# A change to a kernel

A Trainium2 kernel in raw Bass. Each change is traced through the code before it is run; then its result is given, and at the end why.

## The inputs

From the reference program:

~~~python
D_MODEL = 1024
BATCH = 1
SEQ = 512
DEPTH = 2
HEAD_DIM = 64
ROPE_THETA = 10000.0
Q_BLOCK = 128
A_HEADS = 8
A_KV_HEADS = 2
A_WINDOW = 128
B_HEADS = 4
IDX_HEADS = 4
IDX_DIM = 64
IDX_TOPK_MAX = 256
IDX_W_SCALE = (IDX_HEADS * IDX_DIM) ** -0.5
C_HEADS = 4
C_NOPE = 64
C_ROPE = 32
C_V = 64
C_Q_RANK = 256
C_KV_RANK = 128
A_Q = A_HEADS * HEAD_DIM
A_KV = A_KV_HEADS * HEAD_DIM
B_Q = B_HEADS * HEAD_DIM
B_KV = HEAD_DIM
IDX_Q = IDX_HEADS * IDX_DIM
IN_SPLITS = (A_Q, A_KV, A_KV, B_Q, B_KV, B_KV, IDX_Q, IDX_DIM, IDX_HEADS, C_Q_RANK, C_KV_RANK, C_ROPE)
IN_COLS = A_Q + 2 * A_KV + B_Q + 2 * B_KV + IDX_Q + IDX_DIM + IDX_HEADS + C_Q_RANK + C_KV_RANK + C_ROPE
MIX_WIDTH = A_HEADS * HEAD_DIM + B_HEADS * HEAD_DIM + C_HEADS * C_V
N_EXPERTS = 16
N_GROUPS = 4
EXPERTS_PER_GROUP = N_EXPERTS // N_GROUPS
TOP_K = 2
D_EXPERT = 256
DEEPNORM_ALPHA = (2 * DEPTH) ** 0.25
DEEPNORM_BETA = (8 * DEPTH) ** -0.25
LN_EPS = 1e-5
RMS_EPS = 1e-6
N_A_LAYERS = DEPTH // 2
def setup_inputs(seed=0):
    out = dict(first_inputs(seed))
    for name, value in second_inputs(seed + 1).items():
        if name != "x":
            out[name + "_2"] = value
    return out
def setup_inputs(seed=0):
    import zlib
    import numpy as np
    out = dict(_drawn_inputs(seed))
    spreads = {}
    factors = {'attn_sinks': 6.903, 'c_q_norm_g': 8.0, 'c_kv_norm_g': 8.0}
    for name, (base, spread) in spreads.items():
        noise = np.random.default_rng([zlib.crc32(name.encode()), seed]).standard_normal(out[name].shape)
        drawn = base * np.exp(spread * noise) if base else spread * noise
        out[name] = __import__('jax').numpy.asarray(drawn.astype(out[name].dtype))
    for name, factor in factors.items():
        out[name] = (out[name] * factor).astype(out[name].dtype)
    return out
~~~

## The kernel

This version passes the check below. Parts that the changes do not touch are left out, as marked.

~~~python
from contextlib import ExitStack
import numpy as np
import concourse.bass as bass
from concourse import mybir
F32, F32R, I32 = mybir.dt.float32, mybir.dt.float32r, mybir.dt.int32
ALU = mybir.AluOpType
ACT = mybir.ActivationFunctionType
AX = mybir.AxisListType
P, T, D, L = 128, 512, 1024, 2
KD = D // P
NT = T // P
HD = 64
# ... lines 13 to 18 left out
GK = 11
# ... lines 20 to 33 left out
W_FULL, W_KR, W_VA, W_VB, W_UP, W_DOWN = KD * P, KD * 64, KD * P, KD * 68, 12 * P, GK * P
FIRST = [("head", 8), ("head", 9), ("head", 10), ("vb", 0), ("c", 0), ("c", 1), ("c", 2), ("kr", 0), ("va", 0), ("head", 4),
         ("head", 0), ("head", 1), ("head", 2), ("head", 3), ("head", 5), ("head", 6), ("head", 7), ("up", 0)]
F_SIZE = {"head": W_FULL, "c": W_FULL, "va": W_FULL, "vb": W_VB, "kr": W_KR, "up": W_UP}
# ... lines 38 to 41 left out
def build_program(nc, a, out):
    keys_dram = [nc.dram_tensor(f"keys_scratch_{n}", (P, KD * T), F32R, kind="Internal").ap() for n in ("hi", "lo")]
    with ExitStack() as ctx:
# ... lines 45 to 51 left out
        def flat(t):
            return t[:, :, :].rearrange("p k t -> p (k t)")
# ... lines 54 to 57 left out
        xs_hi = sb("xs_hi", [P, KD, T], F32R)
        at_xs_lo = cursor[0]
        xs_lo = sb("xs_lo", [P, KD, T], F32R)
# ... lines 61 to 67 left out
        sum1, sum2, sq = sb("sum1", [P, T]), sb("sum2", [P, T]), sb("squares", [P, 2, T])
        at_rstd = cursor[0]
        rstd = sb("rstd", [P, T])
        at_tmp = cursor[0]
        tmp = sb("tmp", [P, 2, T])
# ... lines 73 to 77 left out
        ngain = sb("ngain", [P, 13, KD])
# ... lines 79 to 86 left out
        nsink, cg, lng = sb("neg_sinks", [P, 8]), sb("c_gain", [P, 3]), sb("ln_gain", [P, 4, KD])
# ... lines 88 to 110 left out
        hs_hi, hs_lo = sb("h_hi", [P, GK, T], F32R), sb("h_lo", [P, GK, T], F32R)
# ... lines 112 to 147 left out
        u0, uw = sb("pool_u", [P, 16 + T]), sb("pool_sum", [P, 2, 16 + T])
# ... lines 149 to 161 left out
        w2_hi, w2_lo = sb("w_ahead_hi", [P, 2, W_FULL], F32R), sb("w_ahead_lo", [P, 2, W_FULL], F32R)
        FOUR_HI = [w2_hi[:, 0, :], w2_hi[:, 1, :], w_hi[:, 0, 0:W_FULL], w_hi[:, 1, 0:W_FULL]]
        FOUR_LO = [w2_lo[:, 0, :], w2_lo[:, 1, :], w_lo[:, 0, 0:W_FULL], w_lo[:, 1, 0:W_FULL]]
        FOUR_BANKS = (0, 1, 5, 6, 7, 4)
        AHEAD = [[F_SIZE[FIRST[q][0]] for q in range(4)], [W_FULL] * 4]
        ps = ctx.enter_context(nc.psum_tensor("ps", [P, 8, T], F32))
        STAT, RB, MB = 2, 3, 4
# ... lines 169 to 175 left out
        acc_free = [sem(f"acc_free{b}") for b in range(RING)]
        consts_made = sem("consts_made")
        tile_ready, xs_hi_done, xs_ready = sem("tile_ready"), sem("xs_hi_done"), sem("xs_ready")
        sq_ready, sq_used = sem("squares_ready"), sem("squares_used")
        x_new, x_landed = sem("x_new"), [sem(f"x_landed{s}") for s in range(2)]
# ... lines 181 to 212 left out
        hk_ready, hk_hi_done, hk_split = sem("hk_ready"), sem("hk_hi_done"), sem("hk_split")
        hk_stored, hk_landed, pos_landed = [sem(f"hk_stored{i}") for i in range(3)], sem("hk_landed"), sem("pos_landed")
        k_hi_done, k_ready = sem("k_hi_done"), sem("k_ready")
        tab_in, tab_done = sem("tab_in"), sem("tab_done")
        y_final, out_stored = sem("y_final"), sem("out_stored")
        JL, AL = N_JOBS // 2, N_ACC // 2
        SECOND = ["ffn0", "pool", "ffn1", "ffn2", "dilated", "ffn3"]
        PAIRS = {"f": 30, "p": 12, "d": 22}
        JS = {n: L * JL + sum(PAIRS[m[0]] for m in SECOND[:i]) for i, n in enumerate(SECOND)}
        AS = {n: L * AL + JS[n] - L * JL for n in SECOND}
        FILL = {"ffn0": 2 * L, "pool": 5, "pool_out": 6, "ffn1": 7, "ffn2": 8, "dilated": 9, "ffn3": 10}
        NORM = {n: 6 + i for i, n in enumerate(
# ... lines 225 to 231 stand in the diff
        COPIES = 12
        def batches():
            for qt in range(NT):
                k0 = max(qt - 1, 0)
                yield dict(sinks=True, tiles=slice(0, 4), at=qt * P, units=[
                    dict(q=heads[64 * h:64 * h + 64, t, qt * P:qt * P + P],
                         keys=[(heads[64 * h:64 * h + 64, 4, k0 * P:qt * P + P], 0)],
                         W=(qt - k0 + 1) * P, mask=mask_a[:, (0 if qt else P):2 * P], scale=0.125,
                         sink=4 * h + t, col=4 * h + t, o=P * t + 64 * h,
                         v=[va[:, b, 64 * h:64 * h + 64] for b in range(k0, qt + 1)]) for t in range(4) for h in range(2)])
            for qt in range(NT):
                yield dict(sinks=False, tiles=slice(6, 8), at=qt * P, units=[
                    dict(q=qc[0:96, h, qt * P:qt * P + P], keys=[(kc[0:96, h, 0:qt * P + P], 0)],
                         W=(qt + 1) * P, mask=mask_c[:, (3 - qt) * P:T], scale=96 ** -0.5, sink=None, col=h, o=64 * h,
                         v=[vc[:, b, 64 * h:64 * h + 64] for b in range(qt + 1)]) for h in range(4)])
            for qt in range(NT):
                yield dict(sinks=False, tiles=slice(4, 6), at=qt * P, units=[
                    dict(q=heads[64 * (h % 2):64 * (h % 2) + 64, 5 + h // 2, qt * P:qt * P + P],
                         keys=[(heads[64 * (h % 2):64 * (h % 2) + 64, 7, 0:qt * P + P], 0)],
                         W=(qt + 1) * P, mask=maskb[:, qt, 0:(qt + 1) * P], scale=0.125, sink=None, col=h, o=64 * h,
                         v=[vb[:, b, 0:64] for b in range(qt + 1)]) for h in range(4)])
        def units_d(e):
            for h in range(2):
                r = slice(64 * h, 64 * h + 64)
                for c in range(4):
                    cols = slice(c * P, c * P + P)
                    yield dict(q=[dq[r, g, cols] for g in range(3)],
                               keys=[(dq[r, 3, :], 0), (dq[r, 4, cols], T), (dq[r, 5, cols], T + P)],
                               W=T + 2 * P, mask=c, scale=0.125, sink=None,
                               v=[dv[:, b, 3 * P * e + g * P + 64 * h:3 * P * e + g * P + 64 * h + 64]
                                  for b, g in ((0, 0), (1, 0), (2, 0), (3, 0), (c, 1), (c, 2))],
# ... lines 263 to 268 stand in the diff
        UN = [dict(un, B=B, last=i == len(ba["units"]) - 1) for B, ba in enumerate(BA) for i, un in enumerate(ba["units"])]
        LAST = [n for n, un in enumerate(UN) if un["last"]]
# ... lines 271 to 273 left out
        KEY_TILES = [(0, 1, 2), (3, 4, 5), (6, 7)]
# ... lines 275 to 280 left out
        def _(sp):
            def load(jp, s, n, src):
                sp.wait_ge(w_split, 2 * jp + s + 1)
                sp.dma_start(stage[:, s, 0:n], src).then_inc(w_landed[s], 16)
            for s in range(2):
                half = slice(s * KD // 2, (s + 1) * KD // 2)
# ... lines 287 to 350 left out
            for name in SECOND:
                j = JS[name]
                if name[0] == "f":
                    n = int(name[3])
                    for g in range(2):
                        first = 1 if n + g == 0 else 0
                        with sp.Fori(first, GK) as i:
                            for s in range(2):
                                load(j + 15 * g + i, s, W_FULL, one(a["f_gu"], n * 44 + g * 22 + s + 2 * i))
                        with sp.Fori(0, 4) as i:
# ... lines 361 to 372 stand in the diff
                else:
                    def qk(p2, e):
                        with sp.Fori(0, 3) as i:
                            for s in range(2):
                                load(j + p2 * 9 + 6 * e + i, s, W_FULL, one(a["d_qk"], p2 * 12 + 6 * e + 2 * i + s))
# ... lines 378 to 391 left out
        def _(pool):
# ... lines 393 to 404 left out
            for l in range(L):
                ahead = 4 if l > 0 else 2
                pool.wait_ge(w_split, RING + 2 * l * JL + ahead)
                for i in range(ahead, 18):
                    jp, s_, n = l * JL + i // 2, i % 2, F_SIZE[FIRST[i][0]]
# ... lines 410 to 426 left out
                for st in range(STEPS):
                    pool.wait_ge(dn_hi, 2 * (l * STEPS + st) + 2)
                    nc.gpsimd.tensor_tensor(m_lo[5][:, :], dn_stage[1][:, :], m_hi[5][:, :].bitcast(F32), ALU.subtract).then_inc(dn_lo_pool, 1)
                add_up(l * 16 + 8, x)
            add_up(SQ["ffn0"])
# ... lines 432 to 434 left out
            for name in ("ffn0_out", "pool", "pool_out", "ffn1", "ffn1_out", "ffn2"):
# ... lines 436 to 444 stand in the diff
            hold(pool, acc_full, 2 * (AS["ffn2"] + 30))
            for t, d in ((ks_hi, keys_dram[0]), (ks_lo, keys_dram[1])):
                pool.dma_start(flat(t), d).then_inc(hk_landed, 16)
            add_up(SQ["dilated"])
            hold(pool, place_free, L + 3)
            pool.dma_start(flat(mask_d), a["mask_d"]).then_inc(mask_landed, 16)
# ... lines 451 to 453 left out
        def _(pe):
# ... lines 455 to 457 left out
                return pe.matmul(o, ll, rh, start=False, stop=stop)
# ... lines 459 to 468 stand in the diff
                                     xs_hi[:, k, :], xs_lo[:, k, :], k == 0, k == KD - 1)
                        if k == KD - 1:
                            last.then_inc(acc_full, 1)
            def first_four(jp, ap, fill, M3=P, meanwhile=None):
                pe.wait_ge(w_split, 2 * (jp + 1) + 2 + RING)
                for b in range(2):
                    pe.wait_ge(acc_free[b], ap + 1)
                for k in range(KD):
                    if k == KD - 1 and meanwhile is not None:
                        meanwhile()
                    pe.wait_ge(xs_ready, 8 * fill + k + 1)
# ... lines 480 to 485 left out
            def job(jp, s, ap, b, hi, lo, K=KD, M=P, waits=None, before=None, order=None, bank=None):
                begin(jp, s, ap, b)
                b = b if bank is None else bank
                for i, k in enumerate(order or range(K)):
                    if before is not None:
                        before(k)
                    if waits is not None:
                        pe.wait_ge(waits[0], waits[1] + k + 1)
                    last = three(ps[0:M, b, :], w_hi[:, s, k * M:k * M + M], w_lo[:, s, k * M:k * M + M],
                                 hi[:, k, :], lo[:, k, :], i == 0, i == K - 1)
                last.then_inc(acc_full, 1)
# ... lines 497 to 508 left out
            def norm_sums(n0, values=None):
                for m in (None, KD - 2, KD - 1):
                    if m is None:
                        pe.wait_ge(sq_used, n0 + KD)
                    else:
                        pe.wait_ge(sq_ready, n0 + m + 1)
                    for q in range(NT):
                        at = slice(q * P, q * P + P)
                        if values is not None:
                            pe.matmul(ps[:, STAT, 0:8], sum1[:, at] if m is None else values[:, m, at],
                                      pick[:, 8 * q + 32:8 * q + 40], start=m is None and q == 0, stop=False)
                        last = pe.matmul(ps[:, STAT, 0:8], sum2[:, at] if m is None else sq[:, m % 2, at],
                                         pick[:, 8 * q:8 * q + 8], start=m is None and q == 0 and values is None,
                                         stop=m == KD - 1 and q == NT - 1)
                    if m is not None:
                        last.then_inc(sq_used, 1)
# ... lines 525 to 531 left out
            def spread(n, banks):
                pe.wait_ge(rstd_ready, n + 1)
                for i, b in enumerate(banks):
                    for q in range(NT):
                        last = pe.matmul(ps[:, b, q * P:q * P + P],
                                         small[:, 4 * i + q:4 * i + q + 1].to_broadcast([P, P]), ident[:, :],
                                         start=True, stop=True)
                last.then_inc(rb_full, 1)
# ... lines 540 to 712 left out
            for l in range(L):
# ... lines 714 to 780 left out
                with_stats(l * 16, lambda m: job(j + 9 + m // 2, m % 2, c + 12 + (m + 1) // 2, 1 - m % 2, xs_hi, xs_lo,
                                                 before=mixed if m == 0 else None,
# ... lines 783 to 799 left out
                moe(l, c)
                keep_clock(4)
# ... lines 802 to 807 stand in the diff
                    job(j + 2, s, c, s, hi, lo, bank=FOUR_BANKS[4 + s])
                for s in range(2):
                    job(j + 3, s, c + 1, s, hi, lo)
            def dense(name):
                j, c, n = JS[name], AS[name], int(name[3])
                first_jobs(name, j, c)
                for g in range(2):
# ... lines 815 to 818 left out
                    if g == 0:
                        with pe.Fori(0, 4) as i:
                            for s in range(2):
                                job(j + 11 + i, s, c + 11 + i, s, hs_hi, hs_lo, K=GK, waits=h_tiles if s == 0 else None)
                with_stats(SQ[name + "_out"],
                           lambda m: job(j + 26 + m // 2, m % 2, c + 26 + m // 2, m % 2, hs_hi, hs_lo, K=GK,
                                         waits=h_tiles if m == 0 else None))
                keep_clock(3)
                spread(NORM[name + "_out"], [RB])
                keep_clock(5 if n < 3 else 0)
# ... lines 829 to 834 stand in the diff
                        job(j + 4 + g, s, c + 4 + g, s, po_hi[:, 2 * g:2 * g + 2, :], po_lo[:, 2 * g:2 * g + 2, :], K=2)
                with_stats(SQ["pool_out"], lambda m: job(j + 8 + m // 2, m % 2, c + 8 + m // 2, m % 2, xs_hi, xs_lo,
                                                         waits=(xs_ready, FILL["pool_out"] * 8) if m == 0 else None))
                keep_clock(3)
                spread(NORM["pool_out"], [RB])
                keep_clock(5)
            def dilated():
                j, c = JS["dilated"], AS["dilated"]
                def two_pairs(p2):
                    n_rope, n_unit, n_v = L * N_ROPE + p2 * 12, L * UNITS + p2 * 16, p2 * 6
                    for e in range(2):
                        jp, cp = j + p2 * 9 + 6 * e, c + p2 * 9 + 6 * e
                        if p2 + e > 0:
                            pe.wait_ge(o_split, p2 * 16 + 8 * e)
                        for i in range(6):
                            hi, lo = (xs_hi, xs_lo) if i < 3 else (ks_hi, ks_lo)
                            late = 1 if p2 + e == 0 and i in (2, 3) else 0
# ... lines 852 to 862 stand in the diff
                            if i >= 3:
                                pe.wait_ge(act_copied, L * COPIES + n_v + i - 2)
# ... lines 865 to 884 left out
        def _(act):
            copy = lambda o, i: nc.scalar.activation(o, i, ACT.Copy)
            def split(jp, s, n, free_at=None):
                act.wait_ge(w_landed[s], 16 * jp + 16)
                if free_at is not None:
                    act.wait_ge(acc_full, free_at)
                copy(w_hi[:, s, 0:n], stage[:, s, 0:n]).then_inc(w_hi_done, 1)
            def split_first(jp, q, n=W_FULL, free_at=None):
                act.wait_ge(w_landed[q % 2], 16 * (jp + q // 2) + 16)
                if free_at is not None:
                    act.wait_ge(acc_full, free_at)
                copy(FOUR_HI[q][:, 0:n], stage[:, q % 2, 0:n]).then_inc(w_hi_done, 1)
            def square(n, s, t):
                act.wait_ge(sq_used, n + 1)
                nc.scalar.activation(sq[:, s:s + 1, :], t, ACT.Square).then_inc(sq_ready, 1)
            def take_x(name):
                for m in range(KD):
                    act.wait_ge(x_new, X_NEW[name] + m + 1)
                    t, hi = x[:, m, :], xs_hi[:, m, :]
# ... lines 904 to 909 stand in the diff
                    act.wait_ge(tile_ready, 8 * f + m + 1)
                    for o in (x[:, m, :], xs_hi[:, m, :]):
                        last = nc.scalar.activation(o, norm_tile(m), ACT.Identity, bias=lng[:, g + 1, m:m + 1],
                                                    scale=lng[:, g, m:m + 1])
                    last.then_inc(xs_hi_done, 1)
            def last_layer_norm():
                f = 2 * L
# ... lines 917 to 927 stand in the diff
                    last = copy(rot[32 * h:32 * h + 32, b, :], ps[32 * (h ^ 1):32 * (h ^ 1) + 32, bank, :])
                last.then_inc(rot_ready, 1)
            def attend(l):
                c0, N = l * UNITS, len(UN)
                def exps(n):
# ... lines 933 to 938 left out
                    nc.scalar.activation(prob[:, b, 0:un["W"]], prob[:, b, 0:un["W"]], ACT.Exp, bias=nmax[:, B % 2, i:i + 1],
                                         scale=-1.0, accum_out=sums_a[:, B % 2, i:i + 1]).then_inc(p_exp, 1)
# ... lines 941 to 945 left out
                for n in range(N + 6):
                    if n + 2 < N:
                        exps(n + 2)
                    if n < N:
                        W = UN[n]["W"]
# ... lines 951 to 961 left out
            def attend_wide(U, c0, hi_of):
# ... lines 963 to 969 left out
                for n in range(N + 1):
# ... lines 971 to 976 left out
                    if n < N:
                        W = U[n]["W"]
# ... lines 979 to 990 left out
            def down_squares(n0, j1, c1, n_w, after, Y=y):
                with act.Fori(0, 3) as i:
                    for s in range(2):
                        split(j1 + i, s, n_w, 2 * (c1 + i) + s + 1)
                        act.wait_ge(acc_free[s], c1 + 2 + i)
                        square(n0 + 2 * i + s, s, Y[:, bass.ds(2 * i + s, 1), :])
                def last_square(i):
                    act.wait_ge(acc_free[i], c1 + 5)
                    square(n0 + 6 + i, i, Y[:, 6 + i:7 + i, :])
                m6, m7 = 2 * (c1 + 3) + 1, 2 * (c1 + 3) + 2
# ... lines 1001 to 1007 stand in the diff
                    split(j1 + 3, 1, W_FULL, m7)
                elif after == "ffn3":
                    last_square(0)
                    split_first(j1 + 3, 0)
# ... lines 1012 to 1023 stand in the diff
                gu0, st0 = l * 4 * STEPS, l * STEPS
                def hi(st, u):
# ... lines 1026 to 1030 left out
                    copy(parts(m_hi[u]), staged(u)).then_inc(gu_hi if u < 4 else dn_hi, 1)
# ... lines 1032 to 1087 left out
            for l in range(L):
                j, c = l * JL, l * AL
                act.preload_act_table(ACT.Exp)
                def index_relu(n):
# ... lines 1092 to 1095 left out
                    nc.scalar.activation(rl[:, n % 2, 0:(qt + 1) * P], ps[:, 6 + n % 2, 0:(qt + 1) * P], ACT.Relu,
                                         scale=1.0 / 16).then_inc(ix_relu, 1)
# ... lines 1098 to 1104 stand in the diff
                    else:
                        split(j + 9, 0, W_FULL, 2 * c + 17)
                    if l > 0 and i in (2, 3):
                        act.wait_ge(acc_free[i % 2], c + 2)
                    if kind == "head":
                        rotate(2 * c + i, i % 2, bank)
                    elif kind == "c":
                        act.wait_ge(acc_full, 2 * c + i + 1)
                        copy(cfeat[:, n, :], ps[:, bank, :]).then_inc(c_copied, 1)
                        act.drain().then_inc(acc_free[i % 2], 1)
# ... lines 1115 to 1144 left out
                for m in range(KD):
                    if m < 6:
                        split(j + 10 + m // 2, m % 2, W_FULL, 2 * (c + 12) + m + 2)
                    act.wait_ge(acc_free[1 - m % 2], c + 14 + (m + 1) // 2)
# ... lines 1149 to 1151 left out
                copy(gates_t[:, :], ps[0:E, 1, :]).then_inc(logits_copied, 1)
                act.drain().then_inc(acc_free[1], 1)
                act.wait_ge(logits_full, l + 1)
# ... lines 1155 to 1163 stand in the diff
                    layer_norm(2 * l + 2, 2)
                else:
                    last_layer_norm()
            def dense(name, after):
                j, c, n = JS[name], AS[name], int(name[3])
# ... lines 1169 to 1175 left out
                for g in range(2):
                    jg, c_g, n_g = j + 15 * g, c + 15 * g, 22 * n + GK * g
                    i0 = 2 - 2 * g
                    if name == "ffn2" and g == 0:
                        for ms in KEY_TILES:
# ... lines 1181 to 1187 stand in the diff
                    silu_pair(jg + 10, c_g + 10, n_g + 10, W_DOWN, W_DOWN)
                    if g == 0:
                        with act.Fori(0, 3) as i:
# ... lines 1191 to 1199 left out
                down_squares(SQ[name + "_out"], j + 27, c + 26, W_DOWN, after)
            dense("ffn0", "pool")
# ... lines 1202 to 1211 stand in the diff
            for m in range(8):
                n_w = 2 * P if m < 6 else W_FULL
                split(j + 5 + m // 2, m % 2, n_w, 2 * c + 8 + m + 1)
                act.wait_ge(tile_ready, 8 * (1 + 2 * L) + m + 1)
                copy(xs_hi[:, m, :], tmp[:, m % 2, :]).then_inc(xs_hi_done, 1)
# ... lines 1217 to 1224 left out
            for p2 in range(2):
                for e in range(2):
                    jp, cp = j + p2 * 9 + 6 * e, c + p2 * 9 + 6 * e
                    for i in range(6):
                        first = p2 + e == 0 and i < 2
                        if not first:
# ... lines 1231 to 1237 stand in the diff
                            copy(rot[:, i % 2, :], ps[:, i % 2, :]).then_inc(v_evacuated, 1)
                            act.drain().then_inc(acc_free[i % 2], 1)
                            split(jp + 4 + i // 2, i % 2, W_FULL, 2 * cp + 7 + i)
# ... lines 1241 to 1249 left out
        def _(v):
            V = nc.vector
            tt, ts, stt = V.tensor_tensor, V.tensor_scalar, V.scalar_tensor_tensor
            def split(jp, s, n):
                v.wait_ge(w_hi_done, 2 * jp + s + 1)
                tt(w_lo[:, s, 0:n], stage[:, s, 0:n], w_hi[:, s, 0:n].bitcast(F32), ALU.subtract).then_inc(w_split, 1)
            def split_first(jp, q, n=W_FULL):
                v.wait_ge(w_hi_done, 2 * jp + q + 1)
                tt(FOUR_LO[q][:, 0:n], stage[:, q % 2, 0:n], FOUR_HI[q][:, 0:n].bitcast(F32), ALU.subtract).then_inc(w_split, 1)
# ... lines 1259 to 1296 left out
            def norm(n, kind, n0, half=False, meanwhile=None):
                norm_columns(n, kind, n0, half)
                if meanwhile is not None:
                    meanwhile()
                hold(v, rb_full, n + 1)
            def low_part(name, m):
                v.wait_ge(xs_hi_done, 8 * FILL[name] + m + 1)
                t, hi, lo = x[:, m, :], xs_hi[:, m, :].bitcast(F32), xs_lo[:, m, :]
                if name == "dilated":
                    t, hi, lo = by_class(t), by_class(hi, True), by_class(lo, True)
# ... lines 1307 to 1319 stand in the diff
                            v.wait_ge(xs_hi_done, 8 * f + m + 1)
                            tt(xs_lo[:, m, :], x[:, m, :], xs_hi[:, m, :].bitcast(F32), ALU.subtract).then_inc(xs_ready, 1)
                    v.drain()
            def rope(a2, r, b, dst, cos, sin, bank=None):
# ... lines 1324 to 1327 left out
                tt(tmp[:, b:b + 1, :], rot[:, b:b + 1, :], sin, ALU.mult).then_inc(acc_free[b], 1)
# ... lines 1329 to 1396 left out
            def attend_wide(U, c0, hi_of, lo_of):
                N, d0 = len(U), c0 - L * UNITS
                def mask_scores(n):
# ... lines 1400 to 1403 left out
                    src = ps[:, bank:bank + 2, :].rearrange("p b t -> p (b t)")[:, 0:W]
# ... lines 1405 to 1421 left out
            def out_tile(ap, s, m, Y, add):
                v.wait_ge(acc_full, 2 * ap + s + 1)
                ym = Y[:, bass.ds(m, 1), :]
                if add:
                    tt(ym, ym, ps[:, s:s + 1, :], ALU.add).then_inc(acc_free[s], 1)
                else:
                    ts(ym, ps[:, s:s + 1, :], 1.0, None, ALU.mult).then_inc(acc_free[s], 1)
            def out_tiles(j1, c1, n_w, after, Y, add, tile=None):
                tile = tile or out_tile
                with v.Fori(0, 3) as i:
# ... lines 1432 to 1451 stand in the diff
                scores, biased, rank, chosen = rt[:, 2, :], rt[:, 3, :], rt[:, 4, :], rt[:, 5, :]
# ... lines 1453 to 1630 left out
            for l in range(L):
# ... lines 1632 to 1705 left out
                for m in range(KD):
# ... lines 1707 to 1710 left out
                    stt(x[:, m, :], x[:, m, :], ALPHA, ps[:, b, :], ALU.mult, ALU.add).then_inc(acc_free[b], 1)
                layer_norm(3 * l + 1, 2 * l + 1, x, l * 16)
                v.wait_ge(r_tanh, l + 1)
                v.wait_ge(dc_made, l + 1)
                ts(dc[:, C_UPPER:C_UPPER + P], mask_a[:, 0:P], 0.0, None, ALU.is_equal)
# ... lines 1716 to 1724 stand in the diff
                v.drain().then_inc(place_free, 1)
# ... lines 1726 to 1746 stand in the diff
            def dense(name, after):
                j, c, n = JS[name], AS[name], int(name[3])
                for i in range(2):
                    scale_gate(c + i, FOUR_BANKS[2 * i])
                    hidden(c + i, 22 * n + i, i, FOUR_BANKS[2 * i + 1])
                for g in range(2):
# ... lines 1753 to 1759 left out
                    def gate_up(i0, i1):
                        with v.Fori(i0, i1) as i:
                            hidden_tile(i)
                    if g == 0:
# ... lines 1764 to 1770 stand in the diff
                        gate_up(5, 6)
                        v.wait_ge(hk_stored[1], 32)
# ... lines 1773 to 1778 stand in the diff
                        angles()
                    split(jg + GK, 0, W_DOWN)
                    scale_gate(c_g + GK - 1)
                    split(jg + GK, 1, W_DOWN)
# ... lines 1783 to 1788 left out
                    out_tiles(jg + 12, c_g + GK, W_DOWN, after if g == 1 else "same", y, g == 1)
# ... lines 1790 to 1820 left out
            def keys_input(ms):
                for m in ms:
# ... lines 1823 to 1831 stand in the diff
            V.memset(u0[:, 0:16], 0.0)
            V.memset(uw[:, 0, 0:16], 0.0)
            V.memset(uw[:, 1, 0:16], 0.0)
# ... lines 1835 to 1845 stand in the diff
                for i in range(g + 1):
                    dst = uw[:, i % 2, :]
                    v.drain()
                    tt(dst[:, 16:16 + T], src[:, 16:16 + T], src[:, 16 - (1 << i):16 + T - (1 << i)], ALU.add)
                    src = dst
# ... lines 1851 to 1868 left out
            out_tiles(j + 9, c + 8, W_FULL, "ffn1", y, False)
# ... lines 1870 to 1874 left out
            cos, sin = dtab[:, 0:1, :], dtab[:, 1:2, :]
            q_tab = [t[:, :].rearrange("p (a t) -> p a t", a=1) for t in (sum1, sum2)]
# ... lines 1877 to 1879 left out
            for p2 in range(2):
                for e in range(2):
                    jp, cp = j + p2 * 9 + 6 * e, c + p2 * 9 + 6 * e
                    for i in range(6):
                        first = p2 + e == 0 and i < 2
# ... lines 1885 to 1891 stand in the diff
                    attend_wide(UD[e], L * UNITS + p2 * 16 + 8 * e,
                                lambda un: dm_hi[un["row"]:un["row"] + 64, bass.ds(2 * p2 + e, 1), un["at"]:un["at"] + P],
                                lambda un: dm_lo[un["row"]:un["row"] + 64, bass.ds(2 * p2 + e, 1), un["at"]:un["at"] + P])
            def back_in_order(ap, s, m, Y, add):
                v.wait_ge(acc_full, 2 * ap + s + 1)
                ts(Y[:, bass.ds(m, 1), :].rearrange("p a (i c) -> p a c i", c=4),
                   ps[:, s:s + 1, :].rearrange("p a (c i) -> p a c i", c=4), 1.0, None, ALU.mult).then_inc(acc_free[s], 1)
            out_tiles(j + 19, c + 18, 4 * P, "ffn3", yd, False, back_in_order)
# ... lines 1900 to 2003 left out
~~~

## The check

Each version is built for the chip and then run in the instruction-level simulator with its race detector on. The run must end, and the outputs must be finite and agree with the reference within bounds. A version can fail by a data race, a semaphore race, a deadlock, NaN or inf, wrong values, a read of memory that it has not written, or a refusal by the build. The simulator fills memory that was never written with NaN and refuses most reads of bytes that still belong to an earlier tile.

## Change 1, to the kernel above

~~~diff
--- before.py
+++ after.py
@@ -225,7 +225,7 @@
             ["ffn0", "ffn0_out", "pool", "pool_out", "ffn1", "ffn1_out", "ffn2", "ffn2_out",
              "dilated", "dilated_out", "ffn3", "ffn3_out"])}
         SQ = {n: 8 * (i - 6) + 32 for n, i in NORM.items()}
-        DILATED_BANKS = (4, 5)
+        PAIRED = {"pool": (5, 6), "dilated": (4, 5)}
         X_NEW = {"pool": 0, "ffn1": 8, "ffn2": 16, "dilated": 24, "ffn3": 32}
         GAIN = {"ffn0": 0, "ffn0_out": 1, "pool": 2, "pool_out": 3, "ffn1": 4, "ffn1_out": 5, "ffn2": 6,
                 "ffn2_out": 7, "dilated": 8, "dilated_out": 9, "ffn3": 10, "ffn3_out": 11, "keys": 12}
@@ -263,6 +263,10 @@
                                row=64 * h, at=c * P)
         def by_class(t, ordered=False):
             return t.rearrange("p (c i) -> p c i", c=4) if ordered else t.rearrange("p (i c) -> p c i", c=4)
+        def key_place(m):
+            if m in KEY_TILES[0]:
+                return tuple(t[:, :, :].rearrange("p a (k t) -> p (a k) t", t=T)[:, m, :] for t in (w2_hi, w2_lo))
+            return hs_hi[:, GK - KD + m, :], hs_lo[:, GK - KD + m, :]
         def norm_tile(m):
             return (tmp, rot)[m // 2 % 2][:, m % 2, :]
         BA, UD = list(batches()), [list(units_d(e)) for e in range(2)]
@@ -361,12 +365,12 @@
                             for s in range(2):
                                 load(j + 15 * g + 11 + i, s, W_DOWN, one(a["f_dn"], n * 16 + g * 8 + s + 2 * i))
                 elif name == "pool":
-                    for q in range(4):
-                        load(j + q // 2, q % 2, W_FULL, a["p_in"][q])
+                    for s in range(2):
+                        load(j, s, W_FULL, a["p_in"][s])
                     sp.wait_ge(place_free, L + 2)
                     sp.dma_start(flat(cnt), a["p_cnt"]).then_inc(late_landed, 16)
                     sp.dma_start(pgain[:, :], a["p_scale"]).then_inc(late_landed, 16)
-                    for w, n, o, i0 in (("p_in", W_FULL, 0, 2), ("p_grp", 2 * P, 4, 0), ("p_out", W_FULL, 8, 0)):
+                    for w, n, o, i0 in (("p_in", W_FULL, 0, 1), ("p_grp", 2 * P, 4, 0), ("p_out", W_FULL, 8, 0)):
                         with sp.Fori(i0, 4) as i:
                             for s in range(2):
                                 load(j + o + i, s, n, one(a[w], 2 * i + s))
@@ -436,9 +440,9 @@
                 add_up(SQ[name])
             for i, ms in enumerate(KEY_TILES):
                 hold(pool, hk_split, ms[-1] + 1)
-                for t, d in ((hs_hi, keys_dram[0]), (hs_lo, keys_dram[1])):
-                    pool.dma_start(d[:, ms[0] * T:(ms[-1] + 1) * T], t[:, GK - KD + ms[0]:GK - KD + ms[-1] + 1, :]
-                                   .rearrange("p k t -> p (k t)")).then_inc(hk_stored[i], 16)
+                for half, ahead, d in ((hs_hi, w2_hi, keys_dram[0]), (hs_lo, w2_lo, keys_dram[1])):
+                    src = flat(ahead)[:, 0:3 * T] if i == 0 else flat(half)[:, (GK - KD + ms[0]) * T:(GK - KD + ms[-1] + 1) * T]
+                    pool.dma_start(d[:, ms[0] * T:(ms[-1] + 1) * T], src).then_inc(hk_stored[i], 16)
             for i in range(len(KEY_TILES)):
                 hold(pool, hk_stored[i], 32)
             add_up(SQ["ffn2_out"])
@@ -459,10 +463,12 @@
             def begin(jp, s, ap, b):
                 pe.wait_ge(w_split, 2 * jp + s + 1 + RING)
                 pe.wait_ge(acc_free[b], ap + 1)
-            def first_pair(jp, ap, fill, banks):
+            def first_pair(jp, ap, fill, banks, meanwhile=None):
                 for s in range(2):
                     begin(jp, s, ap, s)
                 for k in range(KD):
+                    if k == KD - 1 and meanwhile is not None:
+                        meanwhile()
                     pe.wait_ge(xs_ready, 8 * fill + k + 1)
                     for s in range(2):
                         last = three(ps[:, banks[s], :], w_hi[:, s, k * P:k * P + P], w_lo[:, s, k * P:k * P + P],
@@ -802,6 +808,12 @@
                 spread(3 * l + 2, [RB, MB])
                 keep_clock(5)
             def first_jobs(name, j, c, hi=xs_hi, lo=xs_lo):
+                if name in PAIRED:
+                    first_pair(j, c, FILL[name], PAIRED[name], lambda: norm_sums(SQ[name]))
+                    spread(NORM[name], [RB])
+                    for s in range(2):
+                        job(j + 1, s, c, s, hi, lo)
+                    return
                 first_four(j, c, FILL[name], meanwhile=lambda: norm_sums(SQ[name]))
                 spread(NORM[name], [RB])
                 for s in range(2):
@@ -829,6 +841,9 @@
             def pooling():
                 j, c = JS["pool"], AS["pool"]
                 first_jobs("pool", j, c)
+                with pe.Fori(2, 4) as i:
+                    for s in range(2):
+                        job(j + i, s, c + i, s, xs_hi, xs_lo)
                 for g in range(4):
                     pe.wait_ge(k_ready, 2 * g + 2)
                     for s in range(2):
@@ -852,11 +867,10 @@
                             if i == 3:
                                 pe.wait_ge(hk_landed, 32)
                             if p2 + e + i == 0:
-                                first_pair(j, c, FILL["dilated"], DILATED_BANKS)
-                                norm_sums(SQ["dilated"])
+                                first_pair(j, c, FILL["dilated"], PAIRED["dilated"], lambda: norm_sums(SQ["dilated"]))
+                                spread(NORM["dilated"], [RB])
                             elif p2 + e > 0 or i > 1:
-                                job(jp + i // 2, i % 2, cp + i // 2 - late, i % 2, hi, lo,
-                                    before=(lambda k: spread(NORM["dilated"], [RB]) if k == 4 else None) if late and i == 2 else None)
+                                job(jp + i // 2, i % 2, cp + i // 2 - late, i % 2, hi, lo)
                         for i in range(7 if e == 0 else 0):
                             if i < 6:
                                 job(jp + 3 + i // 2, i % 2, cp + 3 + i // 2, i % 2, ks_hi, ks_lo)
@@ -904,6 +918,8 @@
                     if name == "dilated":
                         t, hi = by_class(t), by_class(hi, True)
                     nc.scalar.activation(hi, t, ACT.Identity, scale=ngain[:, GAIN[name], m:m + 1]).then_inc(xs_hi_done, 1)
+                    if name == "ffn3" and m == 0:
+                        split_first(JS[name], 3, W_FULL, 2 * AS[name])
                     square(SQ[name] + m, m % 2, x[:, m:m + 1, :])
             def layer_norm(f, g):
                 for m in range(KD):
@@ -917,11 +933,9 @@
                 for m in range(KD):
                     act.wait_ge(tile_ready, 8 * f + m + 1)
                     nc.scalar.activation(x[:, m, :], norm_tile(m), ACT.Identity, bias=lng[:, 3, m:m + 1], scale=lng[:, 2, m:m + 1])
-                    act.wait_ge(sq_used, SQ["ffn0"] + m + 1)
-                    nc.scalar.activation(sq[:, m % 2, :], norm_tile(m), ACT.Square, bias=lng[:, 3, m:m + 1],
-                                         scale=lng[:, 2, m:m + 1]).then_inc(sq_ready, 1)
                     nc.scalar.activation(xs_hi[:, m, :], norm_tile(m), ACT.Identity, bias=lng_f[:, 1, m:m + 1],
                                          scale=lng_f[:, 0, m:m + 1]).then_inc(xs_hi_done, 1)
+                    square(SQ["ffn0"] + m, m % 2, x[:, m:m + 1, :])
             def rotate(c2, b, bank):
                 act.wait_ge(acc_full, c2 + 1)
                 for h in range(4):
@@ -1001,7 +1015,7 @@
                 if after is None:
                     last_square(0)
                     last_square(1)
-                elif after == "dilated":
+                elif after in PAIRED:
                     split(j1 + 3, 0, W_FULL, m6)
                     last_square(0)
                     last_square(1)
@@ -1012,12 +1026,11 @@
                     last_square(1)
                     split_first(j1 + 3, 1)
                     split_first(j1 + 3, 2, W_FULL, m6)
-                    split_first(j1 + 3, 3, W_FULL, m7)
                 else:
                     split_first(j1 + 3, 0)
+                    last_square(0)
                     split_first(j1 + 3, 1)
                     split_first(j1 + 3, 2, W_FULL, m6)
-                    last_square(0)
                     last_square(1)
                     split_first(j1 + 3, 3, W_FULL, m7)
             def moe(l):
@@ -1098,7 +1111,10 @@
                 for i in range(17):
                     kind, n = FIRST[i]
                     bank = FOUR_BANKS[i] if l > 0 and i < 6 else i % 2
-                    if i < 2 and l > 0:
+                    if l > 0 and i == 0:
+                        for q in (2, 3):
+                            split(j + 2, q % 2, F_SIZE[FIRST[q + 2][0]], 2 * c + q + 1)
+                    if l > 0 and i < 4:
                         pass
                     elif i + 2 < 18:
                         split(j + (i + 2) // 2, i % 2, F_SIZE[FIRST[i + 2][0]], 2 * c + i + 1)
@@ -1155,9 +1171,8 @@
                 nc.scalar.activation(rt[:, 1, :], ps[:, STAT, 0:NT * E], ACT.Tanh, scale=0.5).then_inc(r_tanh, 1)
                 moe(l)
                 for m in range(KD):
-                    if m in (1, 2, 4, 5):
-                        q = (1, 2, 4, 5).index(m)
-                        split_first(j + JL, q, AHEAD[l][q])
+                    if m < 4:
+                        split_first(j + JL, m, AHEAD[l][m])
                     act.wait_ge(acc_free[m % 2], c + 17 + m // 2 + 2)
                     square(l * 16 + 8 + m, m % 2, x[:, m:m + 1, :])
                 if l < L - 1:
@@ -1181,7 +1196,7 @@
                             silu_pair(jg + i0, c_g + i0, n_g + i0, W_FULL, W_FULL)
                             for m in ms:
                                 act.wait_ge(hk_ready, m + 1)
-                                copy(by_class(hs_hi[:, GK - KD + m, :], True), by_class(y[:, m, :])).then_inc(hk_hi_done, 1)
+                                copy(by_class(key_place(m)[0], True), by_class(y[:, m, :])).then_inc(hk_hi_done, 1)
                             i0 += 1
                     with act.Fori(i0, GK - 1) as i:
                         silu_pair(jg + i, c_g + i, n_g + i, W_FULL, W_FULL)
@@ -1202,10 +1217,10 @@
             j, c = JS["pool"], AS["pool"]
             take_x("pool")
             for s in range(2):
-                split(j + 2, s, W_FULL, 2 * (c + 1) + s + 1)
+                split(j + 1, s, W_FULL, 2 * c + s + 1)
             for m in range(8):
                 n_w = W_FULL if m < 6 else 2 * P
-                if m >= 4:
+                if m >= 2:
                     split(j + 1 + m // 2, m % 2, n_w, 2 * c + m + 1)
                 act.wait_ge(c_tile, 3 * L + m + 1)
                 copy(po_hi[:, m, :], tmp[:, m % 2, :]).then_inc(k_hi_done, 1)
@@ -1231,7 +1246,7 @@
                             split(jp + 1 + i // 2, i % 2, W_FULL, 2 * cp + i + 1)
                         if p2 + e == 0 and i in (2, 3):
                             act.wait_ge(acc_free[i % 2], cp + 2)
-                        rotate(2 * cp + i, i % 2, DILATED_BANKS[i] if first else i % 2)
+                        rotate(2 * cp + i, i % 2, PAIRED["dilated"][i] if first else i % 2)
                     for i in range(7 if e == 0 else 0):
                         if i < 6:
                             act.wait_ge(acc_full, 2 * cp + 7 + i)
@@ -1307,13 +1322,14 @@
                 stt(lo, t, ngain[:, GAIN[name], m:m + 1], hi, ALU.mult, ALU.subtract).then_inc(xs_ready, 1)
             def layer_norm(n, f, src, n0, last=False):
                 norm(n, "ln", n0)
-                for i in range(KD + 3):
+                lag = 3 if n % 3 == 1 else 2
+                for i in range(KD + lag):
                     if i < KD:
                         tt(norm_tile(i), src[:, i, :], ps[:, RB, :], ALU.mult)
                     if 1 <= i <= KD:
                         tt(norm_tile(i - 1), norm_tile(i - 1), ps[:, MB, :], ALU.add).then_inc(tile_ready, 1)
-                    if i >= 3:
-                        m = i - 3
+                    if i >= lag:
+                        m = i - lag
                         if last:
                             low_part("ffn0", m)
                         else:
@@ -1432,20 +1448,22 @@
                     for s in range(2):
                         split(j1 + i, s, n_w)
                         tile(c1 + i, s, 2 * i + s, Y, add)
-                if after in ("pool", "ffn1", "ffn2"):
-                    for q in range(3):
-                        split_first(j1 + 3, q)
-                elif after in ("dilated", "same"):
+                if after in ("ffn1", "ffn2"):
+                    split_first(j1 + 3, 0)
+                elif after == "same" or after in PAIRED:
                     split(j1 + 3, 0, W_FULL)
-                for s in range(2):
-                    tile(c1 + 3, s, 6 + s, Y, add)
-                if after == "ffn3":
+                tile(c1 + 3, 0, 6, Y, add)
+                if after in ("ffn1", "ffn2"):
+                    split_first(j1 + 3, 1)
+                    split_first(j1 + 3, 2)
+                elif after == "ffn3":
                     split_first(j1 + 3, 0)
+                tile(c1 + 3, 1, 7, Y, add)
             def rest_of_first(after):
-                if after == "dilated":
+                if after in PAIRED:
                     split(JS[after], 1, W_FULL)
                 else:
-                    for q in range(1 if after == "ffn3" else 3, 4):
+                    for q in ((1, 2) if after == "ffn3" else (3,)):
                         split_first(JS[after], q)
             def router(l):
                 v4 = lambda i: rt[:, i, :].rearrange("p (g e) -> p g e", e=TOKG)
@@ -1716,9 +1734,8 @@
                 router(l)
                 experts(l)
                 for m in range(KD):
-                    if m in (1, 2, 4, 5):
-                        q = (1, 2, 4, 5).index(m)
-                        split_first(j + JL, q, AHEAD[l][q])
+                    if m < 4:
+                        split_first(j + JL, m, AHEAD[l][m])
                     v.wait_ge(acc_full, 2 * c + 34 + m + 1)
                     stt(x[:, m, :], x[:, m, :], ALPHA, ps[:, m % 2, :], ALU.mult, ALU.add).then_inc(acc_free[m % 2], 1)
                 layer_norm(3 * l + 2, 2 * l + 2, x, l * 16 + 8, l == L - 1)
@@ -1726,21 +1743,38 @@
             def statistics(name):
                 def second_weights():
                     for s in range(2):
-                        split(JS[name] + (1 if name == "dilated" else 2), s, W_FULL)
-                if name == "dilated":
-                    second_weights()
-                norm(NORM[name], "rms", SQ[name], meanwhile=None if name == "dilated" else second_weights)
+                        split(JS[name] + (1 if name in PAIRED else 2), s, W_FULL)
+                norm(NORM[name], "rms", SQ[name], meanwhile=second_weights)
                 V.tensor_copy(rstd[:, :], ps[:, RB, :])
                 v.drain()
             def residual(name, t, half, after):
                 norm(NORM[name], "rms", SQ[name], half, (lambda: rest_of_first(after)) if after else None)
-                for m in range(KD + (3 if after else 1)):
-                    if m < KD:
-                        stt(tmp[:, m % 2, :], t[:, m, :], ngain[:, GAIN[name], m:m + 1], ps[:, RB, :], ALU.mult, ALU.mult)
-                    if 1 <= m <= KD:
-                        tt(x[:, m - 1, :], x[:, m - 1, :], tmp[:, (m - 1) % 2, :], ALU.add).then_inc(x_new if after else y_final, 1)
-                    if after and m >= 3:
-                        low_part(after, m - 3)
+                def scaled(m):
+                    stt(tmp[:, m % 2, :], t[:, m, :], ngain[:, GAIN[name], m:m + 1], ps[:, RB, :], ALU.mult, ALU.mult)
+                def added(m):
+                    tt(x[:, m, :], x[:, m, :], tmp[:, m % 2, :], ALU.add).then_inc(x_new if after else y_final, 1)
+                if after is None or after in PAIRED:
+                    for m in range(KD + (3 if after else 1)):
+                        if m < KD:
+                            scaled(m)
+                        if 1 <= m <= KD:
+                            added(m - 1)
+                        if after and m >= 3:
+                            low_part(after, m - 3)
+                        v.drain()
+                else:
+                    scaled(0)
+                    v.drain()
+                    added(0)
+                    for m in range(KD):
+                        if m < KD - 1:
+                            scaled(m + 1)
+                        if m == 0 and after == "ffn3":
+                            split_first(JS[after], 3)
+                        v.drain()
+                        low_part(after, m)
+                        if m < KD - 1:
+                            added(m + 1)
                     v.drain()
                 if after:
                     statistics(after)
@@ -1764,7 +1798,6 @@
                         hidden_tile(2, FOUR_BANKS[4:6])
                     if name == "ffn2" and g == 0:
                         keys_input(KEY_TILES[0])
-                        v.wait_ge(hk_stored[0], 32)
                         for i in (1, 2):
                             hidden_tile(2 + i)
                             keys_input(KEY_TILES[i])
@@ -1773,6 +1806,7 @@
                         gate_up(6, 9)
                         v.wait_ge(hk_stored[2], 32)
                         gate_up(9, GK - 1)
+                        v.wait_ge(hk_stored[0], 32)
                     else:
                         gate_up(3 - 3 * g, GK - 1)
                     if name == "ffn0" and g == 0:
@@ -1823,9 +1857,8 @@
                     stt(y[:, m, :], x[:, m, :], ngain[:, GAIN["keys"], m:m + 1], rstd[:, :], ALU.mult, ALU.mult).then_inc(hk_ready, 1)
                 for m in ms:
                     v.wait_ge(hk_hi_done, m + 1)
-                    k = GK - KD + m
-                    tt(by_class(hs_lo[:, k, :], True), by_class(y[:, m, :]), by_class(hs_hi[:, k, :], True).bitcast(F32),
-                       ALU.subtract).then_inc(hk_split, 1)
+                    hi, lo = key_place(m)
+                    tt(by_class(lo, True), by_class(y[:, m, :]), by_class(hi, True).bitcast(F32), ALU.subtract).then_inc(hk_split, 1)
             statistics("ffn0")
             dense("ffn0", "pool")
             j, c = JS["pool"], AS["pool"]
@@ -1835,11 +1868,11 @@
             v.wait_ge(late_landed, 32)
             for m in range(KD):
                 g = m // 2
-                if m >= 4:
+                if m >= 2:
                     split(j + 1 + m // 2, m % 2, W_FULL if m < 6 else 2 * P)
                 v.wait_ge(acc_full, 2 * c + m + 1)
                 v.drain()
-                tt(u0[:, 16:16 + T], ps[:, FOUR_BANKS[m] if m < 6 else m % 2, :], rstd[:, :], ALU.mult).then_inc(acc_free[m % 2], 1)
+                tt(u0[:, 16:16 + T], ps[:, PAIRED["pool"][m] if m < 2 else m % 2, :], rstd[:, :], ALU.mult).then_inc(acc_free[m % 2], 1)
                 if m >= 2:
                     v.wait_ge(k_hi_done, m - 1)
                 src = u0
@@ -1885,7 +1918,7 @@
                         if not first:
                             split(jp + 1 + i // 2, i % 2, W_FULL)
                         rope(2 * cp + i, L * N_ROPE + p2 * 12 + 6 * e + i, i % 2, dq[:, i:i + 1, :],
-                             *(q_tab if i < 3 else (cos, sin)), DILATED_BANKS[i] if first else None)
+                             *(q_tab if i < 3 else (cos, sin)), PAIRED["dilated"][i] if first else None)
                     for i in range(6 if e == 0 else 0):
                         split(jp + 4 + i // 2, i % 2, W_FULL)
                     v.wait_ge(mask_landed, 16)
~~~

### Trace

1. Hunks in order.
 - `PAIRED` gives pool banks (5,6) and dilated (4,5).
 - `key_place` puts key tiles 0-2 in `w2_hi`/`w2_lo`.
 - SP loads two pool slots first, then `p_in` from i=1.
 - Pool-queue key stores take their source from w2 for tile group 0.
 - `first_pair` gets `meanwhile`; `first_jobs` a paired path; `pooling` a loop over j+2 and j+3; dilated runs `spread` right after its first pair.
 - ACT: `take_x` splits q=3 for ffn3; `last_layer_norm` squares `x`; `down_squares` is reordered; layer l>0 takes `split(j + 2, ...)` earlier; the AHEAD splits move to m<4; pool splits start at j+1 and m>=2.
 - Vector: `lag`, `out_tiles`, `rest_of_first`, AHEAD, `statistics`, `residual`, the `hk_stored[0]` wait, and the pool tile banks.

2. Pool banks and counts. Tiles 0 and 1 go to banks 5 and 6 with ap=c. `job(j + 1, s, c, s)` puts tiles 2 and 3 in banks 0 and 1 after `acc_free[s]` >= c+1. Draining tile 0 makes `acc_free[0]` c+2; draining tile 2 makes it c+3. Does j+2 overwrite tile 2? It uses ap=c+2 and waits for c+3, so tile 2 is drained. For j+3 the wait is c+4, after tile 4. Vector reads `PAIRED["pool"][m] if m < 2 else m % 2`, the same banks.

3. Pool weights. Slot s is refilled for j+1 by `split(j + 1, s, W_FULL, 2 * c + s + 1)`, after the first pair has used it. At m=2 j+2 waits for acc_full 2c+3, at m=5 j+3 waits for 2c+6, and at m=6 j+4 with width 2P waits for 2c+7. Vector mirrors that order. SP waits on `place_free` L+2 before loading j+1; could vector's `statistics("pool")` need j+1 before it has given that increment? The old `second_weights` already split j+2 there, also loaded behind that same wait, and the lines from `dense` to `v.wait_ge(late_landed, 32)` hold only memsets. The increment therefore comes before that point.

4. `norm_sums` inside `first_pair`. It runs before the wait for xs_ready k=7. It needs squares 6 and 7, which ACT makes in `take_x` from `x_new`, with no wait on this pair. Then `spread` waits on `rstd_ready`, given in `norm_columns` before vector's `second_weights`. No cycle, for pool or dilated.

5. Key tiles in w2. The extent is 3*512 = 1536 of 2*1024 columns, and the flattened view matches the store `flat(ahead)[:, 0:3 * T]`. Are ffn2's first weights still being read there? ACT writes after `hk_ready`, which vector gives after its first gate tiles have passed acc_full, so `first_four` is done with slots 0 and 1. ffn3's weights go to w2 only much later; the moved `v.wait_ge(hk_stored[0], 32)` precedes them by far. `hs_hi` columns 3-5 no longer hold keys, so hidden tile 3 may proceed.

6. `residual` in the staggered form. `scaled(0)`, drain, `added(0)`; then at m=0 `scaled(1)`, drain, `low_part(0)`, `added(1)`. Each read of `tmp` or `x` has a drain after its write: `added(1)` reads tmp slot 1, written before that drain, and `low_part(1)` reads x[1] after the next one. At m=7 only the drain and `low_part(7)` remain. The trailing `v.drain()` falls after the loop. Everything is covered.

7. ffn3's q=3. ACT does it after the m=0 high part, waiting for acc_full 2*AS, which is the last dilated output tile. Its stage slot needs q=1 split, done in `rest_of_first`. Vector does q=3 after `added(0)`, so ACT can reach it. The order in both queues is 0, 1, 2, 3. For ffn1 and ffn2 ACT does 0, square 6, 1, 2, square 7, 3; vector does 0, tile 6, 1, 2, tile 7, 3. Each square finds its tile already issued on vector's side without a cycle.

8. `layer_norm` lag 2. `norm_tile` has four slots. Writing tile i reuses slot i-4; by then iteration i-1 has waited on `xs_hi_done` for i-3. Closed, provided ACT has read the tile before that increment.

9. `last_layer_norm`, where the increment moved up. For tile m ACT now issues
 `nc.scalar.activation(x[:, m, :], norm_tile(m), ACT.Identity, ...)`, then the write of `xs_hi[:, m, :]` with `xs_hi_done`, then `square(SQ["ffn0"] + m, m % 2, x[:, m:m + 1, :])`. Both reads of `norm_tile(m)` precede the increment, so step 8 holds. But the square now reads `x[:, m, :]`, written two ACT instructions earlier by the same engine. Before, it read `norm_tile(m)` with its own bias and scale, so ACT never read its own result.

10. Is that write ordered before the read? The body of `square` is `act.wait_ge(sq_used, n + 1)` and the activation. For m=0 this count concerns the earlier use of slot 0; for m=5 it concerns square 3; for m=7 square 5. Nothing that raises it waits for x[m] of this tile. `xs_hi_done` is raised by ACT but waited on by vector, not ACT. No `act.drain()` stands between. FIFO issue does not make the first result visible: the Trainium skill's Vector page measured a ScalarE accumulator output read stale as the next op's `scale` operand, and says a same-engine read-after-write needs a semaphore; one intervening op removed that measured staleness on the chip, yet it gives no ordering that a race detector can follow. This kernel drains between dependent vector instructions, as in `v.drain()` before each `tt(dst[:, ...` in the pool sums. So the pair is an unordered write and read of `x`, for every m from 0 to 7.

11. Remaining places. The AHEAD splits for q=2 and 3 now come at m=2 and 3 with no acc_full wait; whether `w_hi` shares bytes with expert weights is in omitted lines. ACT's early `split(j + 2, ...)` waits for acc_full 2c+3 and 2c+4, which `first_four` should give from its four banks without a drain of tile 0; part of its body is left out. `statistics("dilated")` splits j+1 after `norm_columns`, with PE's sums done earlier, so it closes.

12. Weighing. Banks, counts, key placement and split orders hold on the printed lines. The one fault found is the ACT read of `x[:, m, :]` right behind ACT's own write, with neither drain nor semaphore; it is present on every schedule and reached at the end of the last layer. The values would probably be right in simulation, so the race detector is the likely reporter. The forecast is a data race on `x`; the remaining doubt is whether the detector accepts ACT order with one instruction between.

Verdict before the run: it fails with a data race (chance of passing: 27 in 100).

### Result

The version failed with a data race.

~~~text
RaceCondition: Single-core race (core 0)
READ(x_49) without proper synchronization with prior op WRITE(x_49) which is Activation instruction #1100, but this READ is only synchronized with Activation instructions through #1099.
Prior Instruction I-17075 : ACT Activation wait:S[tile_ready]>=33 out=[dt.float32@x_49_set:[[4096, 128], [1, 512]]] in=[dt.float32@tmp_59_set:[[1024, 128], [1, 512]], dt.float32@ln_gain_78_set+24:[[32, 128], [1, 1]], dt.float32@ln_gain_78_set+16:[[32, 128], [1, 1]], 0] func=ActivationFunctionType.Identity 
Current Instruction I-17078 : ACT Activation wait:S[squares_used]>=33 out=[dt.float32@squares_57_set:[[1024, 128], [1, 512]]] in=[dt.float32@x_49_set:[[4096, 128], [1, 512]], 0, 1, 0] func=ActivationFunctionType.Square  update:S[squares_ready]++1
~~~

## Trying a fix

Steps 9 and 10 found this fault in `last_layer_norm`. The prior write of `x_49` is ACT #1100, I-17075, with `tile_ready` 33; the read is the Square I-17078, with `squares_used` 33, covered only through #1099. A repair must complete ACT's write before ACT's square reads it.

~~~diff
--- before.py
+++ after.py
@@ -936,4 +936,5 @@
                     nc.scalar.activation(xs_hi[:, m, :], norm_tile(m), ACT.Identity, bias=lng_f[:, 1, m:m + 1],
                                          scale=lng_f[:, 0, m:m + 1]).then_inc(xs_hi_done, 1)
+                    act.drain()
                     square(SQ["ffn0"] + m, m % 2, x[:, m:m + 1, :])
             def rotate(c2, b, bank):
~~~

The drain completes the write of `x[:, m, :]` before the square for all eight tiles, and keeps `xs_hi_done` ahead of the square. It waits on no semaphore and changes no count, so it adds no cycle. The run stopped at the last layer norm, so the new pool, key-tile, staggered residual and ffn3 orders were not shown to pass; their printed counts close, but omitted lines leave a hidden second fault possible. Chance of passing: 73 in 100.

The patched version passed the check.

The run confirms that draining ACT before the square removes the reported race for all eight tiles, and that the whole patched version passes; it was not run on a chip. The patch cures the fault and keeps the new order of the change. It gives up an overlap: the square now also waits for the `xs_hi` activation to finish. The pool, key-tile and staggered hunks passed only together, so no run tested one alone.

## Why change 1 failed

Queue order alone does not order a same-engine read after a write. That rule comes from the message and from the Trainium skill's VectorE page.

Before the change the square read `norm_tile(m)` with its own bias and scale, under the `tile_ready` wait on VectorE, so ACT did not read its own output here.

Harm on a chip is unclear: this pair, with one ACT operation between the write and the read, was not run there.

The trace in hindsight. The forecast before the first run was right. Steps 9 and 10 decided it, and they hold. The semaphore reasoning in step 10 recounts correctly (m=0: a wait for 33; m=5: square 3; m=7: square 5).

Steps 3, 4, 5 and 11 lean on left-out lines: `place_free` increments, `norm_columns`, `scale_gate`, and the layout of `w_hi`. The message settles step 12's doubt about the detector, since it refused ACT order with one instruction between. The pass of the patched version shows that the check raised nothing on the rest, including step 11's early splits and AHEAD splits. None of it was run on a chip.

To carry over. When an edit makes an engine read a result that the same engine wrote, as here where a read of `x` replaced a recomputation from the input, check for a drain between the two, or for a wait on a count that can be reached only after that write has completed. An unrelated operation or a slot-reuse wait between them did not count for the race detector.
